# A change to a kernel

A Trainium2 kernel in raw Bass. Each change is traced through the code before it is run; then its result is given, and at the end why.

## The inputs

From the reference program:

~~~python
D_MODEL = 1024
BATCH = 1
SEQ = 256
DEPTH = 1
D_MIX = D_MODEL
D_CONV = D_MIX // 2
CONV_GROUPS = 8
CONV_GROUP_DIM = D_CONV // CONV_GROUPS
CONV_WIDTH = 3
GDN_HEADS = 4
GDN_HEAD_DIM = (D_MIX - D_CONV) // GDN_HEADS
GDN_WIDTH = GDN_HEADS * GDN_HEAD_DIM
GDN_CONV_WIDTH = 4
GDN_CHUNK = 64
D_FF = 2816
NORM_EPS = 1e-6
D_IN_PROJ = 3 * D_CONV + 4 * GDN_WIDTH + 2 * GDN_HEADS
CONV_DIM = 1024
CONV_KERNEL = 31
N_HEADS = 8
QK_NOPE_DIM = 128
QK_ROPE_DIM = 64
V_HEAD_DIM = 128
Q_LORA_RANK = 384
KV_LORA_RANK = 256
ROPE_THETA = 10000.0
Q_BLOCK = 128
D_FF_2 = 4 * D_MODEL
N_BRANCHES = 2
EPS = 1e-6
IN_WIDTHS = (2 * CONV_DIM, Q_LORA_RANK, KV_LORA_RANK, QK_ROPE_DIM, N_BRANCHES * D_MODEL)
IN_DIM = sum(IN_WIDTHS)
IN_SPLIT = tuple(int(v) for v in np.cumsum(IN_WIDTHS)[:-1])
_drawn_inputs = setup_inputs
def setup_inputs(seed=0):
    out = dict(first_inputs(seed))
    for name, value in second_inputs(seed + 1).items():
        if name != "x":
            out[name + "_2"] = value
    return out
def setup_inputs(seed=0):
    import zlib
    import numpy as np
    out = dict(_drawn_inputs(seed))
    spreads = {}
    factors = {'gdn_A_log': 3.783,
     'gdn_dt_bias': 8.0,
     'gdn_out_norm': 3.848,
     'ffn2_norm': 3.378,
     'b_ada_2': 3.886,
     'g_pre_mix_2': 7.503,
     'g_post_mix_2': 8.0,
     'g_pre_mlp_2': 8.0,
     'g_post_mlp_2': 8.0,
     'conv_b_2': 52.902,
     'conv_norm_g_2': 7.974,
     'conv_norm_b_2': 64.0,
     'q_norm_g_2': 8.0,
     'kv_norm_g_2': 8.0}
    for name, (base, spread) in spreads.items():
        noise = np.random.default_rng([zlib.crc32(name.encode()), seed]).standard_normal(out[name].shape)
        drawn = base * np.exp(spread * noise) if base else spread * noise
        out[name] = __import__('jax').numpy.asarray(drawn.astype(out[name].dtype))
    for name, factor in factors.items():
        out[name] = (out[name] * factor).astype(out[name].dtype)
    return out
~~~

## The kernel

This version passes the check below. Parts that the changes do not touch are left out, as marked.

~~~python
from contextlib import ExitStack
import numpy as np
import concourse.bass as bass
from concourse import mybir
F32 = mybir.dt.float32
F32R = mybir.dt.float32r
BF16 = mybir.dt.bfloat16
I32 = mybir.dt.int32
ACT = mybir.ActivationFunctionType
ALU = mybir.AluOpType
AX_X = mybir.AxisListType.X
P = 128
T = 256
D = 1024
KT = D // P
# ... lines 16 to 21 left out
CH = 128
# ... lines 23 to 25 left out
TAPS = 31
PAD = TAPS - 1
NH = 8
NOPE = 128
ROPE = 64
# ... lines 31 to 36 left out
GATE_AT_HEAD = {2: ("gate_a", 0), 4: ("gate_a", 1), 6: ("gate_a", 2), 8: ("gate_a", 3)}
N_VEC = 21
ATT_SCALE = float((NOPE + ROPE) ** -0.5)
SLOTS = 3
# ... lines 41 to 64 left out
STAGE_ROWS = tuple(_rows)
def constants():
# ... lines 67 to 72 left out
    swap = np.zeros((P, P))
# ... lines 74 to 161 left out
        _n += _count
PLAN = slab_plan()
SLAB_OF = {entry: s for s, entry in enumerate(PLAN)}
FIRST = {}
for _s, (_phase, _step) in enumerate(PLAN):
# ... lines 167 to 173 stand in the diff
def slab_dmas(s):
    phase, step = PLAN[s]
    if phase == "mix" and step == MIX_AB:
        return 2
    if phase == "lat" and step == 2:
# ... lines 179 to 188 left out
        self.engine, self.semaphore, self.n = engine, semaphore, 0
# ... lines 190 to 201 left out
def two_blocks(nc, a):
    with ExitStack() as ctx:
# ... lines 204 to 212 left out
        xh = sb("xh", [P, KT, T], F32R)
        xl = sb("xl", [P, KT, T], F32R)
# ... lines 215 to 225 left out
        hid = sb("hid", [P, 4, 2 * T])
# ... lines 227 to 232 left out
        yh = sb("yh", [P, KT, T], F32R)
        yl = sb("yl", [P, KT, T], F32R)
# ... lines 235 to 239 left out
        ps = [ctx.enter_context(nc.psum_tensor(f"ps{i}", [P, 512], F32)) for i in range(8)]
        def const(name, width, rows=P):
            return con[0:rows, C[name]:C[name] + width]
        ident, ones = const("ident", P), const("ones", P)
        eps = const("eps", 1)
        def col(name, t, rows=P):
            g, r = VECS[name]
            return vec[0:rows, g * P + r + t:g * P + r + t + 1]
        def tap(k, t):
            r = k * KT + t
            return vec[:, (2 + r // 124) * P + r % 124:(2 + r // 124) * P + r % 124 + 1]
        def pair(ap):
            return ap.rearrange("p (m t) -> p m t", m=2)
        def spread(ap, n):
            return ap.unsqueeze(1).to_broadcast([ap.shape[0], n, ap.shape[1]])
# ... lines 255 to 291 left out
        UW = T + PAD
        upad = tiles(w2(KT * UW), KT)
        conv = tiles(w2(2048), KT)
# ... lines 295 to 299 left out
        qr_raw = tiles(w_qr[:, 0:1024], 4)
# ... lines 301 to 304 left out
        kr = w2(T)
        cosines = w2(T)
        sines = w2(T)
# ... lines 308 to 311 left out
        ln_squares = tiles(w_qr, KT)
        upad_out = w_qr.rearrange("p (a n) -> p a n", a=2)
        score = [hid[:, n, 0:3 * P] for n in range(2)]
        prob = [hid[:, 2 + n, 0:3 * P] for n in range(2)]
# ... lines 316 to 321 stand in the diff
            if name not in named:
                named[name] = sem("s_" + name)
            return named[name]
        def at(name, count):
            return S(name), count + SHARED.get(name, (name, 0))[1]
# ... lines 327 to 329 left out
        taken = sem("taken")
# ... lines 331 to 340 left out
        def _(sp):
# ... lines 342 to 347 left out
            def wide(s, slot_of, w, c0):
                free(s)
                sp.dma_start(slot(slot_of, KT), rows[w][:, :, bass.ds(c0, 256)]).then_inc(slot_loaded[slot_of % SLOTS], 16)
# ... lines 351 to 377 left out
            for n, c0 in enumerate(MIX_COL):
                s = FIRST["mix"] + n
                if n == MIX_AB:
                    free(s)
                    dst = raw[:, s % SLOTS, 0:KT * P].rearrange("p (k m) -> p k m", k=KT)
# ... lines 383 to 397 left out
            for s in range(FIRST["glu"], FIRST["mlp_in"]):
# ... lines 399 to 411 left out
                elif phase == "uq":
                    free(s)
                    for k in range(3):
                        dst = slot(s, 3)[:, k, :]
                        if n < 2:
                            dst, src = dst.rearrange("p (h c) -> p h c", h=4), uq[:, k, 4 * n:4 * n + 4, 0:NOPE]
                        else:
                            dst, src = dst.rearrange("p (h c) -> p h c", h=NH), uq[:, k, :, NOPE:NOPE + ROPE]
                        sp.dma_start(dst, src).then_inc(slot_loaded[s % SLOTS], 16)
                else:
                    free(s)
                    for k in range(2):
                        dst = slot(s, 2)[:, k, :].rearrange("p (h c) -> p h c", h=NH)
                        sp.dma_start(dst, ukv[:, k, :, n * P:(n + 1) * P]).then_inc(slot_loaded[s % SLOTS], 16)
# ... lines 426 to 439 left out
        def _(pool):
# ... lines 441 to 475 left out
            for k in range(3):
                for t in range(4):
                    dst = cc if k == 0 else g_row
                    ins = pool.tensor_scalar(dst[:, t, :], mpad[:, t, k:k + T], col("conv_short_w", 4 * k + t), 0.0, ALU.mult,
# ... lines 480 to 494 left out
            pool.memset(upad[:, :, 0:PAD], 0.0).then_inc(S("upads"), 1)
# ... lines 496 to 507 left out
            for dst, quarter, shift in ((sines, 0.0, 0.0), (cosines, 0.25, float(np.float32(np.pi / 2)))):
# ... lines 509 to 517 left out
                ins = pool.tensor_scalar(dst, dst, -lim, 0.0, ALU.max, ALU.add)
# ... lines 519 to 523 left out
            for group in POOL_TILES:
                pool.wait_ge(*at("glu", group[-1] // 2 + 1))
                sums = conv[:, group[0]:group[-1] + 1, :]
                for k in range(TAPS):
                    for n, t in enumerate(group):
                        if k == 0:
                            ins = pool.tensor_scalar(conv[:, t, :], upad[:, t, 0:T], tap(0, t), col("conv_b_2", t), ALU.mult,
                                                     ALU.add)
                        else:
                            ins = pool.tensor_scalar(tap_mem[:, n, :], upad[:, t, k:k + T], tap(k, t), 0.0, ALU.mult, ALU.add)
                    ps_(ins)
                    ps_.sync()
                    if k:
                        ins = pool.tensor_tensor(sums, sums, tap_mem[:, :, :], ALU.add)
# ... lines 538 to 548 left out
        def _(act):
# ... lines 550 to 560 left out
            def norm_in(n, ready, gain):
                for t in range(KT):
                    if t % 2 == 0:
                        act.wait_ge(*at(ready, t // 2 + 1))
                    act.activation(xh[:, t, :], resid[:, t, :], ACT.Copy, scale=col(gain, t)).then_inc(S(n + "_xh"), 1)
            def root(n, src, dst, width):
                act.wait_ge(*at(n + "_stat", 1))
                act.activation(dst, src, ACT.Sqrt, scale=1.0 / width, bias=eps[0:dst.shape[0], :]).then_inc(S(n + "_std"), 1)
            def ffn(name):
                s0 = FIRST[name + "_gate"]
                def silu(count):
                    act.wait_ge(*at(name + "_gate", count))
                    act.activation(hid[:, 1, :], hid[:, 0, :], ACT.Silu).then_inc(S(name + "_silu"), 1)
                def round_hidden(count):
                    act.wait_ge(*at(name + "_h", count))
                    act.activation(fh[:, :, :], pair(hid[:, 3, :]), ACT.Copy).then_inc(S(name + "_fh"), 1)
# ... lines 577 to 650 left out
            for n in range(2):
                act.wait_ge(*at("g_spread", n + 1))
                act.activation(g_row[:, 2 * n:2 * n + 2, :], pair(ps[n][:, :]), ACT.Copy).then_inc(S("g_row"), 1)
# ... lines 654 to 668 left out
            for u in range(UNITS):
                dst = k_dec[:, u * P:(u + 1) * P] if u < 4 else k_be[:, (u - 4) * P:(u - 3) * P]
# ... lines 671 to 674 left out
            with act.Fori(0, LEVELS - 1) as i:
                act.wait_ge(*at("inv_x", i * 2 + 2))
                act.activation(x_mat[:, 512:1024], ps[1][:, :], ACT.Copy).then_inc(S("inv_xa"), 1)
            act.wait_ge(*at("w_mm", 1))
            act.activation(x_mat[:, 0:512], ps[1][:, :], ACT.Copy).then_inc(S("w_t"), 1)
            root("short", ps[6][0:8, 0:T], small[0:8, 6, :], 64)
            act.wait_ge(*at("s_mm", 1))
            act.activation(state, ps[2][:, :], ACT.Copy).then_inc(S("state"), 1)
            act.wait_ge(*at("o_mm", 1))
            act.activation(o_t[:, :, 0:CH], tiles(ps[3][:, :], 4), ACT.Copy).then_inc(S("o_t"), 1)
            cast(s0 + 13 + 3)
            act.wait_ge(*at("o_mm", 2))
            act.activation(o_t[:, :, CH:2 * CH], tiles(ps[2][:, :], 4), ACT.Copy).then_inc(S("o_t"), 1)
# ... lines 688 to 690 left out
            for n in range(2):
                act.wait_ge(*at("short_out", n + 1))
                act.wait_ge(taken, FIRST["mix_out"])
                act.activation(xh[:, 2 * n:2 * n + 2, :], cb[:, 2 * n:2 * n + 2, :], ACT.Copy).then_inc(S("mo_xh"), 1)
# ... lines 695 to 698 left out
            for n in range(2):
                act.wait_ge(*at("gdn_out", n + 1))
                act.activation(xh[:, 4 + 2 * n:6 + 2 * n, :], o_t[:, 2 * n:2 * n + 2, :], ACT.Copy).then_inc(S("mo_xh"), 1)
# ... lines 702 to 706 left out
            for t in range(KT):
                act.wait_ge(*at("ffn2_resid", t // 2 + 1))
                act.activation(qn[:, t, :], resid[:, t, :], ACT.Square, scale=col("final_norm", t)).then_inc(S("fg_sq"), 1)
            root("f", ps[6][:, 0:T], std[:, :], D)
            act.wait_ge(*at("m2", 1))
            act.activation(kr, kr_raw, ACT.Sqrt, scale=1.0 / D, bias=eps).then_inc(S("g_std"), 1)
            for t in range(KT):
                act.wait_ge(*at("h_f", t + 1))
                act.activation(xh[:, t, :], kn[:, t, :], ACT.Identity, bias=ada[:, t:t + 1]).then_inc(S("h_xh"), 1)
            for n in range(4):
# ... lines 717 to 721 left out
                act.activation(hid[:, 0, :], ps[5 + 2 * (n % 2)][:, :], ACT.Sigmoid).then_inc(S("glu_sig"), 1)
                cast(s + 4)
            act.wait_ge(*at("angles", 1))
            act.activation(sines, sines, ACT.Sin).then_inc(S("rope_tables"), 1)
            act.activation(cosines, cosines, ACT.Sin).then_inc(S("rope_tables"), 1)
            s = FIRST["lat"]
            for n in range(3):
                cast(s + n + 3)
                act.wait_ge(taken, s + n + 1)
                bank = ps[4 + n % 2]
                if n < 2:
                    act.activation(lat[:, 2 * n:2 * n + 2, :], pair(bank[:, :]), ACT.Copy).then_inc(S("lat"), 1)
                else:
                    act.activation(lat[:, 4, :], bank[:, 0:T], ACT.Copy).then_inc(S("lat"), 1)
                    act.activation(kr_raw, bank[:, T:2 * T], ACT.Copy).then_inc(S("lat"), 1)
            act.wait_ge(*at("lat", 4))
            act.activation(lat_sq, lat[:, :, :], ACT.Square).then_inc(S("lat_sq"), 1)
            def gate_logits(phase, n, bank):
                s = SLAB_OF[phase, n]
                cast(s + 3)
                act.wait_ge(taken, s + 1)
                act.activation(gate_mem[phase][:, 2 * n:2 * n + 2, :], pair(bank[:, :]), ACT.Copy).then_inc(S("logits"), 1)
            gate_logits("gate_b", 0, ps[5])
            act.wait_ge(*at("lat_stat", 1))
            act.activation(hid[:, 0, 0:T], ps[6][:, 0:T], ACT.Sqrt, scale=1.0 / Q_LAT, bias=eps).then_inc(S("lat_std"), 1)
            act.activation(hid[:, 0, T:2 * T], ps[6][:, T:2 * T], ACT.Sqrt, scale=1.0 / KV_LAT, bias=eps).then_inc(S("lat_std"), 1)
            for t in range(5):
                act.wait_ge(*at("lat_n", 1))
                gain = col("q_norm_g_2", t) if t < 3 else col("kv_norm_g_2", t - 3)
                act.activation(yh[:, t, :], lat[:, t, :], ACT.Copy, scale=gain).then_inc(S("lat_yh"), 1)
            gate_logits("gate_b", 1, ps[4])
            gate_logits("gate_b", 2, ps[5])
            for n in range(3):
                s = FIRST["uq"] + n
                cast(s + 3)
# ... lines 757 to 763 stand in the diff
            for b, bank in enumerate(KEY_BANKS):
                act.activation(kn[:, 2 * b:2 * b + 2, :], pair(ps[bank][:, :]), ACT.Copy).then_inc(S("k"), 1)
            cast(s + 4)
            act.wait_ge(taken, s + 2)
            act.wait_ge(*at("lat_yl", 5))
            for b, bank in enumerate(VALUE_BANKS):
                act.activation(v[:, b // 2, (b % 2) * 512:(b % 2 + 1) * 512], ps[bank][:, :], ACT.Copy).then_inc(S("v"), 1)
            def attn_exp(h):
# ... lines 772 to 774 left out
                for qt in range(2):
                    w = (qt + 1) * P
                    o = qt * P
                    act.activation(prob[h % 2][:, o:o + w], score[h % 2][:, o:o + w], ACT.Exp,
                                   scale=ATT_SCALE, bias=att_col[:, 8 * (h % 2) + 2 + qt:8 * (h % 2) + 3 + qt],
                                   accum_out=att_col[:, 8 * (h % 2) + 4 + qt:8 * (h % 2) + 5 + qt]).then_inc(S("att_exp"), 1)
            def attn_scale(h):
                c = 8 * (h % 2)
                act.wait_ge(*at("att_inv", h + 1))
                st(act.activation(prob[h % 2][:, 0:P], prob[h % 2][:, 0:P], ACT.Copy, scale=att_col[:, c + 6:c + 7]))
                act.activation(prob[h % 2][:, P:3 * P], prob[h % 2][:, P:3 * P], ACT.Copy, scale=att_col[:, c + 7:c + 8])\
# ... lines 786 to 804 stand in the diff
                    attn_out(h - 2)
                if h + 1 < NH:
                    attn_exp(h + 1)
            for b in range(4):
                act.wait_ge(*at("ln_cen", b + 1))
                act.activation(ln_squares[:, 2 * b:2 * b + 2, :], conv[:, 2 * b:2 * b + 2, :], ACT.Square).then_inc(S("ln_sq"), 1)
            act.wait_ge(*at("logits", 8))
            act.activation(gate_mem["gate_b"], gate_mem["gate_b"], ACT.Sigmoid).then_inc(S("gates"), 1)
            act.activation(gate_mem["gate_a"], gate_mem["gate_a"], ACT.Sigmoid).then_inc(S("gates"), 1)
            s = FIRST["attn_out"]
# ... lines 815 to 817 left out
            for t in range(KT):
                act.wait_ge(*at("ln_n", t // 2 + 1))
                act.activation(conv[:, t, :], conv[:, t, :], ACT.Silu, scale=col("conv_norm_g_2", t),
                               bias=col("conv_norm_b_2", t)).then_inc(S("ln_silu"), 1)
                act.wait_ge(*at("ln_silu", t + 1))
                act.activation(xh[:, t, :], conv[:, t, :], ACT.Copy).then_inc(S("c_xh"), 1)
# ... lines 824 to 826 left out
            for n in range(4):
                cast(FIRST["conv_out"] + n + 3)
                act.wait_ge(*at("mixed", n + 1))
                act.activation(yh[:, 2 * n:2 * n + 2, :], kn[:, 2 * n:2 * n + 2, :], ACT.Copy).then_inc(S("w_yh"), 1)
            for n in range(4):
                s = FIRST["w_out"] + n
                act.wait_ge(taken, s + 1)
                act.activation(conv[:, 2 * n:2 * n + 2, :], pair(ps[4 + n % 2][:, :]), ACT.Copy).then_inc(S("y"), 1)
                act.wait_ge(*at("y", n + 1))
                act.activation(v_sq[:, 2 * n:2 * n + 2, :], conv[:, 2 * n:2 * n + 2, :], ACT.Square).then_inc(S("y_sq"), 1)
# ... lines 837 to 844 left out
            for t in range(KT):
                act.wait_ge(*at("h2_f", t + 1))
                act.activation(xh[:, t, :], qn[:, t, :], ACT.Identity, bias=ada[:, 24 + t:25 + t]).then_inc(S("h2_xh"), 1)
            s0 = FIRST["mlp_in"]
            def square(count):
                act.wait_ge(*at("mlp_relu", count))
                act.activation(fh[:, :, :], pair(hid[:, 0, :]), ACT.Square).then_inc(S("mlp_fh"), 1)
# ... lines 852 to 868 left out
            for n in range(4):
                act.wait_ge(*at("z_bank", n + 1))
                act.activation(v_sq[:, 2 * n:2 * n + 2, :], pair(ps[n][:, :]), ACT.Square).then_inc(S("z_sq"), 1)
# ... lines 872 to 877 left out
        def _(dve):
            st = Steps(dve, s_vstep)
            def sub(s):
                n = slab_floats(s)
                dve.wait_ge(high_done, s + 1)
                dve.tensor_tensor(wl[:, s % SLOTS, 0:n], raw[:, s % SLOTS, 0:n], wh[:, s % SLOTS, 0:n].bitcast(F32),
                                  ALU.subtract).then_inc(low_done, 1)
            def sub_in_loop(s, i, per):
                dve.wait_ge(high_done, i * per + (s + 1))
                dve.tensor_tensor(wl[:, s % SLOTS, :], raw[:, s % SLOTS, :], wh[:, s % SLOTS, :].bitcast(F32),
                                  ALU.subtract).then_inc(low_done, 1)
            def norm_in(n, gain):
                for t in range(KT):
                    dve.wait_ge(*at(n + "_xh", t + 1))
                    dve.scalar_tensor_tensor(xl[:, t, :], resid[:, t, :], col(gain, t), xh[:, t, :].bitcast(F32),
                                             ALU.mult, ALU.subtract).then_inc(S(n + "_xl"), 1)
            def inverse(n, dst, src):
                dve.wait_ge(*at(n + "_std", 1))
                dve.reciprocal(dst, src).then_inc(S(n + "_rstd"), 1)
# ... lines 897 to 899 left out
            def ffn(name, n):
                s0 = FIRST[name + "_gate"]
                def gate(s, count):
                    dve.wait_ge(taken, s + 1)
                    scaled(pair(hid[:, 0, :]), ps[4]).then_inc(S(name + "_gate"), 1)
                def up(s, count):
                    dve.wait_ge(taken, s + 1)
                    scaled(pair(hid[:, 2, :]), ps[5]).then_inc(S(name + "_up"), 1)
                def hidden(count):
                    dve.wait_ge(*at(name + "_silu", count))
                    dve.wait_ge(*at(name + "_up", count))
                    dve.tensor_tensor(hid[:, 3, :], hid[:, 1, :], hid[:, 2, :], ALU.mult).then_inc(S(name + "_h"), 1)
# ... lines 912 to 917 left out
                if name == "ffn1":
                    dve.wait_ge(*at("vec_turned", 2))
                    for g in range(4):
                        ins = dve.tensor_copy(vec[:, g * P:g * P + STAGE_ROWS[g]], ps[1][:, g * P:g * P + STAGE_ROWS[g]])
                    ins.then_inc(S("vec"), 1)
# ... lines 923 to 944 left out
            for b in range(4):
                dve.tensor_copy(resid[:, 2 * b:2 * b + 2, :], pair(ps[4 + b][:, :])).then_inc(S("x_in"), 1)
# ... lines 947 to 963 left out
            def evac(n, dst):
                dve.wait_ge(taken, s0 + n + 1)
                scaled(dst, ps[4 + n % 2]).then_inc(S("mix_evac"), 1)
                dve.wait_ge(*at("mix_evac", n + 1))
            for n in range(6):
                evac(n, qkvp[:, 2 * n:2 * n + 2, 3:3 + T])
                for k in range(4):
                    for t in (2 * n, 2 * n + 1):
                        if k == 0:
                            ins = dve.tensor_scalar(qkv[:, t, :], qkvp[:, t, 0:T], col("gdn_conv_w", t), None, ALU.mult)
                        else:
                            ins = dve.scalar_tensor_tensor(qkv[:, t, :], qkvp[:, t, k:k + T], col("gdn_conv_w", 12 * k + t),
                                                           qkv[:, t, :], ALU.mult, ALU.add)
                        if k == 3:
                            ins.then_inc(S("conv4_done"), 1)
# ... lines 979 to 1033 left out
            for u in range(UNITS):
                c, h = u // HEADS, u % HEADS
                ins = dve.tensor_scalar(dt_mat[:, u * P:(u + 1) * P], g_row[:, h, c * CH:(c + 1) * CH], cols[:, u:u + 1], 0.0,
                                        ALU.subtract, ALU.min)
            st(ins)
            dve.tensor_tensor(cols[:, 24:28], g_row[:, :, CH - 1], cols[:, 0:4], ALU.subtract).then_inc(S("dt_diff"), 1)
# ... lines 1040 to 1053 left out
            for b in range(2):
                dve.wait_ge(*at("at_mm", b + 1))
                ins = dve.tensor_tensor(at_mat[:, b * 512:(b + 1) * 512], ps[b][:, :], dt_mat[:, b * 512:(b + 1) * 512], ALU.mult)
            ins.then_inc(S("at_done"), 1)
# ... lines 1058 to 1067 left out
            for b in range(2):
                dve.tensor_tensor(tiles(tt_mat[:, b * 512:(b + 1) * 512], 4), spread(ident, 4),
                                  tiles(b_mat[:, b * 512:(b + 1) * 512], 4), ALU.subtract).then_inc(S("inv_t"), 1)
# ... lines 1071 to 1077 left out
            def level(i, last=False):
# ... lines 1079 to 1084 left out
                for b in range(2):
                    for n, m in enumerate((t_mat, tt_mat)):
# ... lines 1087 to 1089 left out
                        dve.tensor_tensor(m[:, b * 512:(b + 1) * 512], m[:, b * 512:(b + 1) * 512], ps[2 + b + 2 * n][:, :],
                                          ALU.subtract).then_inc(S("inv_t"), 1)
# ... lines 1092 to 1101 left out
            for b in range(2):
                dve.wait_ge(*at("short_spread", b + 1))
                bank = ps[(6, 0)[b]]
                for t in (2 * b, 2 * b + 1):
                    ins = dve.scalar_tensor_tensor(cb[:, t, :], cc[:, t, :], col("conv_out_norm", t),
                                                   bank[:, (t % 2) * T:(t % 2 + 1) * T], ALU.mult, ALU.mult)
                ins.then_inc(S("short_out"), 1)
            evac(14, gz[:, 2:4, :])
            for b in range(2):
                dve.wait_ge(*at("mo_xh", b + 1))
                dve.tensor_tensor(xl[:, 2 * b:2 * b + 2, :], cb[:, 2 * b:2 * b + 2, :], xh[:, 2 * b:2 * b + 2, :].bitcast(F32),
                                  ALU.subtract).then_inc(S("mo_xl"), 1)
# ... lines 1114 to 1123 left out
            for b in range(2):
                dve.wait_ge(*at("mo_xh", b + 3))
                dve.tensor_tensor(xl[:, 4 + 2 * b:6 + 2 * b, :], o_t[:, 2 * b:2 * b + 2, :],
                                  xh[:, 4 + 2 * b:6 + 2 * b, :].bitcast(F32), ALU.subtract).then_inc(S("mo_xl"), 1)
# ... lines 1128 to 1137 left out
            for t in range(KT):
# ... lines 1139 to 1142 left out
                dve.tensor_scalar(resid[:, t, :], resid[:, t, :], col("final_norm", t), None, ALU.mult).then_inc(S("x2_scaled"), 1)
# ... lines 1144 to 1160 left out
            inverse("g", hid[:, 0, 0:T], kr)
            st(dve.tensor_tensor(hid[:, 0, 0:T], hid[:, 0, 0:T], rstd[:, :], ALU.mult))
            st.sync()
            dve.wait_ge(*at("x2_scaled", KT))
            for n in range(KT + 2):
                if n < KT:
                    dve.scalar_tensor_tensor(kn[:, n, :], resid[:, n, :], mods[:, 0, n:n + 1], hid[:, 0, 0:T], ALU.mult,
# ... lines 1168 to 1172 left out
                dve.scalar_tensor_tensor(xl[:, t, :], kn[:, t, :], ada[:, t:t + 1], xh[:, t, :].bitcast(F32), ALU.add,
                                         ALU.subtract).then_inc(S("h_xl"), 1)
            st(dve.tensor_tensor(resid[:, :, :], resid[:, :, :], spread(rstd[:, :], KT), ALU.mult))
            dve.wait_ge(*at("upads", 1))
            taps_left = [(group, k) for group in DVE_TILES for k in range(TAPS)]
            def convolve(n):
                for _ in range(min(n, len(taps_left))):
# ... lines 1180 to 1189 stand in the diff
            for n in range(4):
                s = FIRST["glu"] + 2 * n
                sub(s + 3)
                dve.wait_ge(*at("glu_sig", n + 1))
                dve.tensor_tensor(upad[:, 2 * n:2 * n + 2, PAD:PAD + T], pair(ps[4 + 2 * (n % 2)][:, :]), pair(hid[:, 0, :]),
# ... lines 1195 to 1203 left out
            sub(SLAB_OF["gate_b", 0] + 3)
            convolve(1)
            dve.wait_ge(*at("lat_std", 2))
            st(dve.reciprocal(hid[:, 1, :], hid[:, 0, :]))
            st.sync()
            st(dve.tensor_tensor(lat[:, 0:3, :], lat[:, 0:3, :], spread(hid[:, 1, 0:T], 3), ALU.mult))
            dve.tensor_tensor(lat[:, 3:5, :], lat[:, 3:5, :], spread(hid[:, 1, T:2 * T], 2), ALU.mult).then_inc(S("lat_n"), 1)
            dve.wait_ge(*at("lat_n", 1))
            for t in range(5):
                gain = col("q_norm_g_2", t) if t < 3 else col("kv_norm_g_2", t - 3)
                dve.wait_ge(*at("lat_yh", t + 1))
                dve.scalar_tensor_tensor(yl[:, t, :], lat[:, t, :], gain, yh[:, t, :].bitcast(F32), ALU.mult, ALU.subtract)\
# ... lines 1216 to 1219 left out
            st(dve.tensor_tensor(kr, kr_raw, cosines, ALU.mult))
            st(dve.tensor_tensor(hid[:, 2, 0:T], ps[7][:, 0:T], sines, ALU.mult))
            st.sync()
            dve.tensor_tensor(kr, kr, hid[:, 2, 0:T], ALU.add).then_inc(S("kr"), 1)
            sub(SLAB_OF["gate_b", 1] + 3)
            sub(SLAB_OF["gate_b", 2] + 3)
            for n in range(3):
                sub(FIRST["uq"] + n + 3)
                convolve(3)
            sub(FIRST["ukv"] + 3)
            convolve(3)
            dve.wait_ge(*at("q", 6))
# ... lines 1232 to 1238 stand in the diff
            sub(FIRST["ukv"] + 4)
            def attn_max(h):
                c = 8 * (h % 2)
                dve.wait_ge(*at("att_s", h + 1))
                st(dve.tensor_tensor(score[h % 2], ps[h % 2][:, 0:3 * P], const("causal", 3 * P), ALU.add))
# ... lines 1244 to 1248 left out
                    .then_inc(S("att_max"), 1)
            def attn_norm(h):
                c = 8 * (h % 2)
                dve.wait_ge(*at("att_exp", 2 * (h + 1)))
# ... lines 1253 to 1259 stand in the diff
                st(dve.tensor_scalar(rstd[:, :], ps[0][:, 0:T], 1.0 / D, None, ALU.mult))
                st.sync()
                for b in range(4):
                    dve.tensor_tensor(conv[:, 2 * b:2 * b + 2, :], conv[:, 2 * b:2 * b + 2, :], spread(rstd[:, :], 2),
                                      ALU.subtract).then_inc(S("ln_cen"), 1)
            sub(SLAB_OF["gate_b", 3] + 3)
            attn_max(0)
            for h in range(NH + 3):
# ... lines 1268 to 1273 left out
                if h < NH - 1:
                    convolve(5 if h in GATE_AT_HEAD else 4)
                if h == NH - 1:
                    convolve(2 * TAPS)
# ... lines 1278 to 1281 left out
                if h in GATE_AT_HEAD:
                    sub(SLAB_OF[GATE_AT_HEAD[h]] + 3)
            def mix_b(n):
                dve.wait_ge(taken, FIRST["attn_out"] + n + 1)
                dve.wait_ge(*at("gates", 2))
                dve.tensor_tensor(kn[:, 2 * n:2 * n + 2, :], pair(ps[4 + n % 2][:, :]), gate_mem["gate_b"][:, 2 * n:2 * n + 2, :],
                                  ALU.mult).then_inc(S("mixed_b"), 1)
# ... lines 1289 to 1299 left out
            for t in range(KT):
                dve.wait_ge(*at("c_xh", t + 1))
                dve.tensor_tensor(xl[:, t, :], conv[:, t, :], xh[:, t, :].bitcast(F32), ALU.subtract).then_inc(S("c_xl"), 1)
# ... lines 1303 to 1307 left out
            def low_mixed(n):
                dve.wait_ge(*at("w_yh", n + 1))
                dve.tensor_tensor(yl[:, 2 * n:2 * n + 2, :], kn[:, 2 * n:2 * n + 2, :], yh[:, 2 * n:2 * n + 2, :].bitcast(F32),
                                  ALU.subtract).then_inc(S("w_yl"), 1)
            for n in range(4):
# ... lines 1313 to 1317 left out
                dve.wait_ge(*at("mixed_b", 4))
# ... lines 1319 to 1327 left out
            def gained(n, src, gain, done):
                for t in (2 * n, 2 * n + 1):
                    ins = dve.tensor_scalar(qn[:, t, :], src(t), mods[:, gain, t:t + 1], None, ALU.mult)
                ins.then_inc(S(done), 1)
# ... lines 1332 to 1346 left out
            for n in range(KT + 2):
# ... lines 1348 to 1354 left out
                dve.scalar_tensor_tensor(xl[:, t, :], qn[:, t, :], ada[:, 24 + t:25 + t], xh[:, t, :].bitcast(F32), ALU.add,
                                         ALU.subtract).then_inc(S("h2_xl"), 1)
            sub(FIRST["w_out"] + 3 + 3)
            s0 = FIRST["mlp_in"]
            def relu(s):
                dve.wait_ge(taken, s + 1)
                dve.tensor_scalar(hid[:, 0, :], ps[4][:, :], 0.0, None, ALU.max).then_inc(S("mlp_relu"), 1)
            def rest(count):
                dve.wait_ge(*at("mlp_relu", count))
                dve.tensor_tensor(hid[:, 1, :], hid[:, 0, :], hid[:, 0, :], ALU.mult).then_inc(S("mlp_sq"), 1)
# ... lines 1365 to 1392 left out
        def _(pe):
            def wide(s, bank, x, y, tile_ready=None, tile_base=0, slab=None, m_tiles=2, inputs=range(KT)):
                slab = s if slab is None else slab
                pe.wait_ge(low_done, s + 1)
                n = KT * P * m_tiles
                h, l = (w[:, slab % SLOTS, 0:n].rearrange("p (k m) -> p k m", k=KT) for w in (wh, wl))
                for m in range(m_tiles):
                    for k in inputs:
                        if tile_ready is not None and m == 0:
                            pe.wait_ge(*at(tile_ready, tile_base(k)))
                        for j, (w, r) in enumerate(((h, x), (h, y), (l, x))):
                            mm = pe.matmul(bank[:, m * T:(m + 1) * T], w[:, k, m * P:(m + 1) * P], r[:, k, :],
                                           start=(m == 0 and k == 0 and j == 0), stop=(k == KT - 1 and j == 2),
                                           skip_group_check=True)
                if inputs[-1] == KT - 1:
                    mm.then_inc(taken, 1)
# ... lines 1409 to 1429 left out
            def one(k):
# ... lines 1431 to 1621 left out
            for n in range(4):
# ... lines 1623 to 1625 left out
                wide(s, ps[4 + 2 * (n % 2)], xh, xl, "h_xl" if n == 0 else None, one)
                wide(s + 1, ps[5 + 2 * (n % 2)], xh, xl)
            s = FIRST["lat"]
            pe.wait_ge(*at("glu", 3))
            for n in range(3):
                if n == 2:
                    pe.wait_ge(*at("lat", 1))
                wide(s + n, ps[4 + n % 2], xh, xl)
            pe.wait_ge(*at("lat", 2))
            wide(SLAB_OF["gate_b", 0], ps[5], xh, xl)
# ... lines 1636 to 1643 left out
            swap = const("swap", P)
            pe.matmul(ps[7][:, 0:T], swap, kr_raw, start=True, stop=True).then_inc(S("kr_swap"), 1)
            wide(SLAB_OF["gate_b", 1], ps[4], xh, xl)
            pe.wait_ge(*at("logits", 1))
            wide(SLAB_OF["gate_b", 2], ps[5], xh, xl)
# ... lines 1649 to 1654 stand in the diff
                for m in range(4):
                    for k in range(3):
# ... lines 1657 to 1671 stand in the diff
                    for j, (w, r) in enumerate(((h, yh), (h, yl), (l, yh))):
                        mm = pe.matmul(ps[KEY_BANKS[m // 2]][:, (m % 2) * T:(m % 2 + 1) * T], w[:, k, m * P:(m + 1) * P],
                                       r[:, 3 + k, :], start=(m % 2 == 0 and k == 0 and j == 0), stop=(k == 1 and j == 2),
                                       skip_group_check=True)
# ... lines 1676 to 1688 stand in the diff
                                       start=(k == 0 and j == 0), stop=(k == 1 and j == 2), skip_group_check=True)
            mm.then_inc(taken, 1)
            def scores(h):
                if h >= 2:
                    pe.wait_ge(*at("att_max", h - 1))
                bank, off = ps[h % 2], ROPE * (h % 2)
                for qt in range(2):
                    out = bank[:, qt * P:qt * P + (qt + 1) * P]
                    n = (qt + 1) * P
                    pe.matmul(out, qn[:, h, qt * P:(qt + 1) * P], kn[:, h, 0:n], start=(qt == 0), stop=False, skip_group_check=True)
                    mm = pe.matmul(out, qr[off:off + ROPE, h // 2, qt * P:(qt + 1) * P], kr[off:off + ROPE, 0:n], start=False,
                                   stop=True, skip_group_check=True)
# ... lines 1701 to 1722 stand in the diff
            for h in range(NH + 2):
                if h + 1 < NH:
                    scores(h + 1)
# ... lines 1726 to 1733 stand in the diff
                    weigh(h - 2)
                if h == NH:
                    pe.wait_ge(*at("conv_done", 1))
                    for k in range(KT):
                        mm = pe.matmul(ps[0][:, 0:T], ones, conv[:, k, :], start=(k == 0), stop=(k == KT - 1),
                                       skip_group_check=True)
                    mm.then_inc(S("ln_mean"), 1)
            def four(phase, x, y, freed, first=None, base=one, start_free=None, between=None):
                for n in range(4):
                    if n < 2 and start_free:
                        pe.wait_ge(*at(*start_free[n]))
                    if n >= 2:
                        pe.wait_ge(*at(freed, n - 1))
                    wide(FIRST[phase] + n, ps[4 + n % 2], x, y, first if n == 0 else None, base)
                    if between:
                        between(n)
            def norm_sums(n):
# ... lines 1751 to 1757 stand in the diff
                    pe.wait_ge(*at("y_sq", b + 1))
                    for k in (2 * b, 2 * b + 1):
                        mm = pe.matmul(ps[6][:, 0:T], ones, v_sq[:, k, :], start=(k == 0), stop=(k == KT - 1),
                                       skip_group_check=True)
                if n == 3:
                    mm.then_inc(S("y_stat"), 1)
            pe.wait_ge(*at("ln_rstd", 1))
            four("w_out", yh, yl, "y", "w_yl", lambda k: k // 2 + 1, start_free=(("mixed", 3), ("mixed", 4)), between=y_sums)
# ... lines 1766 to 1769 left out
            wide(s0, ps[4], xh, xl, "h2_xl", one)
            with pe.Fori(0, (MLP_STEPS - 1) // SLOTS) as i:
                for r in range(SLOTS):
                    s = s0 + 1 + 2 * r
                    pe.wait_ge(*at("mlp_relu", i * 3 + (r + 1)))
                    wide(i * 6 + s, ps[4], xh, xl, slab=s)
# ... lines 1776 to 1810 left out
~~~

## The check

Each version is built for the chip and then run in the instruction-level simulator with its race detector on. The run must end, and the outputs must be finite and agree with the reference within bounds. A version can fail by a data race, a semaphore race, a deadlock, NaN or inf, wrong values, a read of memory that it has not written, or a refusal by the build. The simulator fills memory that was never written with NaN and refuses most reads of bytes that still belong to an earlier tile.

## Change 1, to the kernel above

~~~diff
--- before.py
+++ after.py
@@ -167,7 +167,9 @@
     FIRST.setdefault(_phase, _s)
 N_SLABS = len(PLAN)
 MIX_COL = [1536, 1792, 2048, 2304, 2560, 2816, -1, 512, 768, 1024, 1280, 0, 256, 3072, 3328]
-KEY_BANKS, VALUE_BANKS = (0, 1, 6, 7), (4, 5, 0, 1)
+QUERY_BANKS = ((0, 1), (6, 7), (4, 5))
+KEY_BANKS, VALUE_BANKS = (6, 7, 0, 1), (6, 7, 0, 1)
+CONV_BANK = {2: (2, 0), 3: (2, 1), 4: (3, 0), 5: (3, 1)}
 MIX_AB = 6
 OUT_ORDER = ((0, 0), (0, 1), (1, 0), (1, 1))
 ADA_AFTER = (4, 8, 12, 14)
@@ -316,6 +318,11 @@
         prob_t = [pt_mem[:, n * 3 * P:(n + 1) * 3 * P] for n in range(2)]
         gate_mem = {"gate_b": tiles(con[:, N_CONST_BOTH:N_CONST_BOTH + KT * T], KT), "gate_a": qn}
         assert used["w1"] <= 17600 and used["w2"] <= 13560, used
+        def head_out(h):
+            return ps[(4, 7)[h % 2]][:, 0:T]
+        def conv_sum(t):
+            bank, half = CONV_BANK[t]
+            return ps[bank][:, half * T:(half + 1) * T]
         named = {}
         def S(name):
             name = SHARED.get(name, (name, 0))[0]
@@ -757,7 +764,7 @@
                 act.wait_ge(taken, s + 1)
                 dst = qn[:, 4 * n:4 * n + 4, :] if n < 2 else qr_raw[:, :, :]
                 for b in range(2):
-                    act.activation(dst[:, 2 * b:2 * b + 2, :], pair(ps[2 * n + b][:, :]), ACT.Copy).then_inc(S("q"), 1)
+                    act.activation(dst[:, 2 * b:2 * b + 2, :], pair(ps[QUERY_BANKS[n][b]][:, :]), ACT.Copy).then_inc(S("q"), 1)
             s = FIRST["ukv"]
             cast(s + 3)
             act.wait_ge(taken, s + 1)
@@ -786,19 +793,19 @@
                     .then_inc(S("att_norm"), 1)
             def attn_probs(h):
                 act.wait_ge(*at("att_turned", h + 1))
-                act.activation(prob_t[h % 2], ps[2 + h % 2][:, 0:3 * P], ACT.Copy).then_inc(S("att_pt"), 1)
+                act.activation(prob_t[h % 2], ps[6][:, 0:3 * P], ACT.Copy).then_inc(S("att_pt"), 1)
             def attn_out(h):
                 act.wait_ge(*at("att_o", h + 1))
                 if h == 0:
                     act.wait_ge(taken, FIRST["ukv"] + 2)
-                act.activation(yh[:, h, :], ps[4 + h % 2][:, 0:T], ACT.Copy).then_inc(S("o_yh"), 1)
-            gate_logits("gate_b", 3, ps[7])
+                act.activation(yh[:, h, :], head_out(h), ACT.Copy).then_inc(S("o_yh"), 1)
+            gate_logits("gate_b", 3, ps[6])
             attn_exp(0)
             for h in range(NH + 2):
                 if h < NH:
                     attn_scale(h)
                 if h in GATE_AT_HEAD:
-                    gate_logits(*GATE_AT_HEAD[h], ps[6 + GATE_AT_HEAD[h][1] % 2])
+                    gate_logits(*GATE_AT_HEAD[h], ps[5])
                 if 1 <= h <= NH:
                     attn_probs(h - 1)
                 if h >= 2:
@@ -1180,10 +1187,11 @@
                     group, k = taps_left.pop(0)
                     for t in group:
                         if k == 0:
-                            ins = dve.tensor_scalar(conv[:, t, :], upad[:, t, 0:T], tap(0, t), col("conv_b_2", t),
+                            ins = dve.tensor_scalar(conv_sum(t), upad[:, t, 0:T], tap(0, t), col("conv_b_2", t),
                                                     ALU.mult, ALU.add)
                         else:
-                            ins = dve.scalar_tensor_tensor(conv[:, t, :], upad[:, t, k:k + T], tap(k, t), conv[:, t, :],
+                            dst = conv_sum(t) if k < TAPS - 1 else conv[:, t, :]
+                            ins = dve.scalar_tensor_tensor(dst, upad[:, t, k:k + T], tap(k, t), conv_sum(t),
                                                            ALU.mult, ALU.add)
                     st(ins)
                     st.sync()
@@ -1232,7 +1240,7 @@
             st(dve.tensor_tensor(qr[:, :, :], qr_raw[:, :, :], spread(cosines, 4), ALU.mult))
             for b in range(2):
                 dve.wait_ge(*at("q_swap", b + 1))
-                st(dve.tensor_tensor(pair(hid[:, 2 + b, :]), pair(ps[2 + b][:, :]), spread(sines, 2), ALU.mult))
+                st(dve.tensor_tensor(pair(hid[:, 2 + b, :]), pair(ps[4 + b][:, :]), spread(sines, 2), ALU.mult))
             st.sync()
             dve.tensor_tensor(qr[:, :, :], qr[:, :, :], tiles(hid[:, 2:4, :].rearrange("p a t -> p (a t)"), 4), ALU.add)\
                 .then_inc(S("qr"), 1)
@@ -1253,7 +1261,7 @@
                 dve.reciprocal(att_col[:, c + 6:c + 8], att_col[:, c + 4:c + 6]).then_inc(S("att_inv"), 1)
             def attn_rest(h):
                 dve.wait_ge(*at("o_yh", h + 1))
-                dve.tensor_tensor(yl[:, h, :], ps[4 + h % 2][:, 0:T], yh[:, h, :].bitcast(F32), ALU.subtract)\
+                dve.tensor_tensor(yl[:, h, :], head_out(h), yh[:, h, :].bitcast(F32), ALU.subtract)\
                     .then_inc(S("o_yl"), 1)
             def centre():
                 dve.wait_ge(*at("ln_mean", 1))
@@ -1649,6 +1657,8 @@
             for n in range(3):
                 s = FIRST["uq"] + n
                 pe.wait_ge(low_done, s + 1)
+                if n == 1:
+                    pe.wait_ge(*at("kr", 1))
                 if n == 2:
                     pe.wait_ge(*at("logits", 3))
                 h, l = (w[:, s % SLOTS, 0:1536].rearrange("p (k m) -> p k m", k=3) for w in (wh, wl))
@@ -1657,15 +1667,14 @@
                         if n == 0 and m == 0:
                             pe.wait_ge(*at("lat_yl", k + 1))
                         for j, (w, r) in enumerate(((h, yh), (h, yl), (l, yh))):
-                            mm = pe.matmul(ps[2 * n + m // 2][:, (m % 2) * T:(m % 2 + 1) * T], w[:, k, m * P:(m + 1) * P],
+                            mm = pe.matmul(ps[QUERY_BANKS[n][m // 2]][:, (m % 2) * T:(m % 2 + 1) * T], w[:, k, m * P:(m + 1) * P],
                                            r[:, k, :], start=(m % 2 == 0 and k == 0 and j == 0), stop=(k == 2 and j == 2),
                                            skip_group_check=True)
                 mm.then_inc(taken, 1)
             s = FIRST["ukv"]
             pe.wait_ge(low_done, s + 1)
             pe.wait_ge(*at("lat_yl", 5))
-            pe.wait_ge(*at("q", 2))
-            pe.wait_ge(*at("kr", 1))
+            pe.wait_ge(*at("q", 4))
             h, l = (w[:, s % SLOTS, :].rearrange("p (k m) -> p k m", k=2) for w in (wh, wl))
             for m in range(NH):
                 for k in range(2):
@@ -1676,13 +1685,12 @@
             mm.then_inc(taken, 1)
             pe.wait_ge(*at("q", 6))
             for b in range(2):
-                pe.matmul(pair(ps[2 + b][:, :]), swap, qr_raw[:, 2 * b:2 * b + 2, :], start=True, stop=True).then_inc(S("q_swap"), 1)
+                pe.matmul(pair(ps[4 + b][:, :]), swap, qr_raw[:, 2 * b:2 * b + 2, :], start=True, stop=True).then_inc(S("q_swap"), 1)
             pe.wait_ge(low_done, s + 2)
             h, l = (w[:, (s + 1) % SLOTS, :].rearrange("p (k m) -> p k m", k=2) for w in (wh, wl))
             for b, bank in enumerate(VALUE_BANKS):
                 tk, half = b // 2, b % 2
-                if b == 2:
-                    pe.wait_ge(*at("k", 2))
+                pe.wait_ge(*at("k", b + 1))
                 for k in range(2):
                     for j, (w, r) in enumerate(((h, yh), (h, yl), (l, yh))):
                         mm = pe.matmul(ps[bank][:, :], r[:, 3 + k, tk * P:(tk + 1) * P], w[:, k, half * 512:(half + 1) * 512],
@@ -1701,22 +1709,24 @@
                 mm.then_inc(S("att_s"), 1)
             def turn(h):
                 pe.wait_ge(*at("att_norm", h + 1))
-                if h >= 2:
-                    pe.wait_ge(*at("att_pt", h - 1))
+                if h == 0:
+                    pe.wait_ge(*at("logits", 4))
+                if h:
+                    pe.wait_ge(*at("att_pt", h))
                 for j in range(3):
-                    mm = pe.transpose(ps[2 + h % 2][:, j * P:(j + 1) * P], prob[h % 2][:, j * P:(j + 1) * P], ident)
+                    mm = pe.transpose(ps[6][:, j * P:(j + 1) * P], prob[h % 2][:, j * P:(j + 1) * P], ident)
                 mm.then_inc(S("att_turned"), 1)
             def weigh(h):
                 pe.wait_ge(*at("att_pt", h + 1))
                 if h >= 2:
                     pe.wait_ge(*at("o_yl", h - 1))
-                bank = ps[4 + h % 2]
+                bank = head_out(h)
                 pe.matmul(bank[:, 0:T], v[:, 0, h * P:(h + 1) * P], prob_t[h % 2][:, 0:T], start=True, stop=False,
                           skip_group_check=True)
                 pe.matmul(bank[:, P:T], v[:, 1, h * P:(h + 1) * P], prob_t[h % 2][:, T:T + P], start=False, stop=True,
                           skip_group_check=True).then_inc(S("att_o"), 1)
-            pe.wait_ge(*at("k", 4))
-            wide(SLAB_OF["gate_b", 3], ps[7], xh, xl)
+            pe.wait_ge(*at("v", 1))
+            wide(SLAB_OF["gate_b", 3], ps[6], xh, xl)
             pe.wait_ge(*at("v", 4))
             pe.wait_ge(*at("qr", 1))
             scores(0)
@@ -1726,8 +1736,8 @@
                 if h in GATE_AT_HEAD:
                     n = GATE_AT_HEAD[h][1]
                     if n:
-                        pe.wait_ge(*at("logits", 3 + n))
-                    wide(SLAB_OF[GATE_AT_HEAD[h]], ps[6 + GATE_AT_HEAD[h][1] % 2], xh, xl)
+                        pe.wait_ge(*at("logits", 4 + n))
+                    wide(SLAB_OF[GATE_AT_HEAD[h]], ps[5], xh, xl)
                 if 1 <= h <= NH:
                     turn(h - 1)
                 if h >= 2:
@@ -1751,7 +1761,7 @@
                 if n == 0:
                     pe.wait_ge(*at("att_max", NH))
                     column_sums("ln", lambda k: ln_squares[:, k, :], KT, ps[1][:, 0:T], ("ln_sq", 1), by_pair=True)
-            four("attn_out", yh, yl, "mixed_b", "o_yl", one, start_free=(("o_yl", 7), ("o_yl", 8)), between=norm_sums)
+            four("attn_out", yh, yl, "mixed_b", "o_yl", one, start_free=(("o_yl", 7), ("logits", 8)), between=norm_sums)
             four("conv_out", xh, xl, "mixed", "c_xl", one, start_free=(("mixed_b", 3), ("mixed_b", 4)))
             def y_sums(n):
                 for b in ((), (0,), (1,), (2, 3))[n]:
~~~

### Trace

1. Hunks, in order.
- Constants: `QUERY_BANKS` is ((0,1),(6,7),(4,5)), `KEY_BANKS` and `VALUE_BANKS` are both (6,7,0,1), and `CONV_BANK` puts tiles 2..5 in halves of banks 2 and 3.
- Helpers: `head_out(h)` is bank 4 or 7, and `conv_sum(t)` is a 256-column half.
- ACT: q reads move; probabilities are read from bank 6; head outputs use `head_out`; gate_b 3 is in bank 6 and all gate_a in bank 5.
- DVE: taps 0..29 sum in PSUM and tap 30 writes `conv`; the query swap is read from banks 4 and 5; `attn_rest` uses `head_out`.
- PE: `kr` wait moved to uq n=1; keys wait q 4; q_swap goes to banks 4 and 5; values wait `k` b+1.
- PE, attention: `turn` uses bank 6 with new waits; `weigh` uses `head_out`; gate_b 3 waits v 1; gate_a waits logits 4+n; `attn_out` n=1 waits logits 8.

2. Queries. n=0 keeps banks 0 and 1. n=1 formerly wrote 2 and 3 and now writes 6 and 7. Is the latent statistic in ps[6] still being read? ACT reads both halves with increments of `lat_std`. DVE waits lat_std 2, makes `lat_n`, ACT makes `lat_yh`, DVE makes `lat_yl`, and PE waits lat_yl 1..3 in n=0. The reads are therefore complete before n=1. Bank 7 holds `kr_swap`; its reader is `ps[7][:, 0:T]` times `sines`, then `st.sync()`, then the add that increments `kr`. `if n == 1: pe.wait_ge(*at("kr", 1))` orders it. DVE reaches that add without any query result, so no cycle forms.

3. n=2 writes banks 4 and 5, the same banks as the old `2 * n + m // 2`. Gate_b 1 is in 4 and gate_b 2 in 5; `logits` 3 covers both evacuations. ACT reads with `QUERY_BANKS[n][b]`, matching PE's `QUERY_BANKS[n][m // 2]`.

4. Keys. m=0,1 go to bank 6, m=2,3 to 7, m=4,5 to 0, m=6,7 to 1. The earlier readers are q 1,2 (banks 0,1) and q 3,4 (banks 6,7). The wait q 4 covers all four. ACT's copies for n=0 and n=1 wait `taken` for those slabs only, and PE has already finished them, so the stronger wait can be met. The removed `kr` wait was moved earlier on the same queue, so `scores` still follows it.

5. Query swap. PE waits q 6, when ACT has finished reading banks 4 and 5, then writes them with start=True. DVE waits `q_swap` b+1 and reads `ps[4 + b]`. PE later waits `qr` 1 before `scores(0)`, so any `weigh` on bank 4 or gate on bank 5 follows these reads. Between those points PE uses only 6, 7, 0, 1 for values and 6 for gate_b 3. No overlap.

6. Values. For b=0..3 the banks are 6,7,0,1, and `k` 1..4 counts the evacuation of the same list position. Could PE and ACT wait on each other? ACT waits taken s+1, set at the end of the key matmuls, then copies all four banks. Its later `cast(s + 4)` and `taken, s + 2` need the values only afterwards. Closed. ACT reads values by `enumerate(VALUE_BANKS)`, so v 1 frees 6, v 2 frees 7, and v 4 frees all.

7. Gate_b 3 in bank 6 waits v 1, which is bank 6's value evacuation. It formerly waited k 4, which the value loop now includes at b=3. ACT reads ps[6] in `gate_logits("gate_b", 3, ps[6])`. Scores in banks 0 and 1 wait v 4.

8. Turns in a single bank. `turn(0)`, in PE trip h=1, waits att_norm 1 and logits 4. ACT does gate_b 3 before `attn_exp(0)`, so logits 4 arrives earlier. `turn(1)` waits att_pt 1, made by `attn_probs(0)` in ACT trip 1. Does ACT trip 1 need a later PE action? `attn_scale(1)` needs exp and reciprocal of head 1, whose scores PE issued in trip 0; `attn_probs(0)` needs `turn(0)`. Both are earlier. Middle trip h=4: PE issues scores 5, gate_a 1, then `turn(3)` waiting att_norm 4 and att_pt 3; ACT's `attn_probs(2)` is in its trip 3. Last: `turn(7)` at h=8 waits att_pt 7, made in ACT trip 7. No cycle, and no bank-6 write meets a read.

9. Head outputs. Heads 0,2,4,6 use bank 4 and 1,3,5,7 bank 7. `weigh(h)` with h>=2 waits o_yl h-1, the DVE read of head h-2, the same bank. That DVE read follows `o_yh`, so the ACT and DVE reads do not collide. `weigh(1)` in bank 7 follows v 4. The slice `bank[:, 0:T]` of a 256-column view is in bounds, as is `bank[:, P:T]`.

10. Gate_a in bank 5. Head 2, n=0: the former reader was the q_swap read, closed by `qr` 1. n=1 waits logits 5, which is four gate_b plus gate_a 0; n=3 waits 7. At h=8 PE waits 7, set in ACT trip 6. Then `attn_out` n=0 uses bank 4 with o_yl 7, head 6's last read. n=1 uses bank 5 with logits 8, gate_a 3's read. Does dropping o_yl 8 lose an input order? `first="o_yl"` waits `one(k)` for each k in n=0. Closed.

11. Convolution. `scalar_tensor_tensor` takes `upad` from SBUF and `conv_sum` from PSUM, so there is one PSUM tensor input, and the tap scalar is SBUF. The Trainium skill's PSUM page allows VectorE one PSUM tensor input and 4-byte writes. 256 columns per tile fit half a 512-column bank. k=0 writes the whole half before k=1 reads it; `st(ins)` and `st.sync()` separate taps. Tap 30 writes `conv[:, t, :]`, so the later consumers find the sum in SBUF under the old name. The last trip, `convolve(2 * TAPS)`, drains the list.

12. Does any engine touch banks 2 and 3 meanwhile? The printed GLU uses 4..7, latents 4 and 5, gates 4, 5 and 6, kr 7, queries and values 0,1,4..7, turns 6. Every former printed user of 2 and 3 (query n=1, q_swap, turn, their ACT and DVE reads) has been moved. LayerNorm sums use 0 and 1; `y_sums` uses 6, after `weigh(7)` has waited att_pt 8. The later `z_bank` use follows the convolution. Bits of PSUM do not matter for the sums in banks 2 and 3, since VectorE writes do not use them and PE's next matmul in each of these banks has a start.

13. `DVE_TILES` is left out. If it held a tile outside 2..5, `CONV_BANK[t]` would fail; nothing printed shows that. Two groups' worth, `2 * TAPS`, fits the four keys taken as pairs. The last release of banks 2 and 3 before the GLU also lies in omitted lines.

14. Weighing: no fault is met on the printed lines. The riskiest new access is the long-lived DVE sum in banks 2 and 3; it closes because `turn` and its reader now name `ps[6]`, and the q_swap lines name `ps[4 + b]`. The next riskiest, query n=1 into bank 7, is closed by the `kr` wait. The forecast is a pass, with residual doubt from the omitted tile list and earlier bank use.

Verdict before the run: it passes the check (chance of passing: 85 in 100).

### Result

The version passed the check. It also gave the right result on a Trainium2 chip.

## Why change 1 passed

A near version failed with a data race:

~~~text
PsumBankConflict: PSUM bank conflict (core 0): PE WRITE(ps4) and the earlier Activation READ(ps4) both use PSUM bank 4, partitions 0-31, and nothing orders them: the earlier instruction is Activation instruction #331 and engine PE is only synchronized with Activation instructions through #330.
Prior Instruction I-1443 : ACT Activation wait:S[taken]>=104 out=[dt.float32r@yh_set:[[2048, 128], [1, 256]]] in=[dt.float32@ps4_set:[[512, 128], [1, 256]], 0, 1, 0] func=ActivationFunctionType.Copy  update:S[s_y_high]++1
[cut]
~~~

From that version to this one:

~~~diff
--- before.py
+++ after.py
@@ -320,5 +320,5 @@
         assert used["w1"] <= 17600 and used["w2"] <= 13560, used
         def head_out(h):
-            return ps[4][:, (h % 2) * T:(h % 2 + 1) * T]
+            return ps[(4, 7)[h % 2]][:, 0:T]
         def conv_sum(t):
             bank, half = CONV_BANK[t]
@@ -794,5 +794,5 @@
             def attn_probs(h):
                 act.wait_ge(*at("att_turned", h + 1))
-                act.activation(prob_t[h % 2], ps[6 + h % 2][:, 0:3 * P], ACT.Copy).then_inc(S("att_pt"), 1)
+                act.activation(prob_t[h % 2], ps[6][:, 0:3 * P], ACT.Copy).then_inc(S("att_pt"), 1)
             def attn_out(h):
                 act.wait_ge(*at("att_o", h + 1))
@@ -1712,8 +1712,8 @@
                 if h == 0:
                     pe.wait_ge(*at("logits", 4))
-                if h >= 2:
-                    pe.wait_ge(*at("att_pt", h - 1))
+                if h:
+                    pe.wait_ge(*at("att_pt", h))
                 for j in range(3):
-                    mm = pe.transpose(ps[6 + h % 2][:, j * P:(j + 1) * P], prob[h % 2][:, j * P:(j + 1) * P], ident)
+                    mm = pe.transpose(ps[6][:, j * P:(j + 1) * P], prob[h % 2][:, j * P:(j + 1) * P], ident)
                 mm.then_inc(S("att_turned"), 1)
             def weigh(h):
@@ -1762,5 +1762,5 @@
                     pe.wait_ge(*at("att_max", NH))
                     column_sums("ln", lambda k: ln_squares[:, k, :], KT, ps[1][:, 0:T], ("ln_sq", 1), by_pair=True)
-            four("attn_out", yh, yl, "mixed_b", "o_yl", one, start_free=(("o_yl", 8), ("logits", 8)), between=norm_sums)
+            four("attn_out", yh, yl, "mixed_b", "o_yl", one, start_free=(("o_yl", 7), ("logits", 8)), between=norm_sums)
             four("conv_out", xh, xl, "mixed", "c_xl", one, start_free=(("mixed_b", 3), ("mixed_b", 4)))
             def y_sums(n):
~~~

The easiest place to break is the head output. In the near version `head_out` was `ps[4][:, (h % 2) * T:(h % 2 + 1) * T]`, so heads 0 and 1 shared bank 4 in different columns.

`weigh(1)` waits only `att_pt` 2, because its `o_yl` wait is under `if h >= 2`. In ACT trip 2, `attn_probs(1)` is issued before `attn_out(0)`, so `att_pt` 2 does not cover head 0's copy out of ps4. The message fits: the ACT read of ps4 is #331, PE is synchronized through #330, and `S[taken]>=104` matches the wait that only `if h == 0` adds. The PE write's instruction is not printed, but `weigh(1)` is the first printed PE write to ps4 after head 0's, and every later one comes after a wait on `o_yl`.

The rule is the message's (same bank, nothing orders them) and the PSUM page's: different engines on one bank and quadrant collide even at disjoint columns.

Now `ps[(4, 7)[h % 2]][:, 0:T]` puts head 1 in bank 7. Bank 4 is next written by `weigh(2)`, which waits `o_yl` 1; `attn_rest(0)` makes that after waiting `o_yh` 1, so both reads are done. Bank 7 is free for this because turns use `ps[6]` alone, with `att_pt` h waited before every `turn(h)` after the first. The passing version also ran right on the chip; no chip run of the near one is shown.

The trace in hindsight. Step 9 decided it: alternate heads in banks 4 and 7, `o_yl` h-1 before reuse, and `v` 4 before bank 7's first head. Step 8 gave the single turn bank that makes room.

Step 12 is too wide as worded: not "Every former printed user of 2 and 3" was moved. `act.activation(state, ps[2][:, :], ACT.Copy)`, the `o_t` copies from ps[3] and ps[2], and the inverse's `ps[2 + b + 2 * n]` remain; they come earlier in the program.

Steps 11 and 13 rested on the left-out `DVE_TILES`: `convolve(2 * TAPS)` takes at most 62 entries, so the drain was a guess. Step 11's "The last trip" is also wrong as worded: that call is under `if h == NH - 1`, trip 7 of a DVE loop over `range(NH + 3)`. The pass settles for the run program the doubts about `CONV_BANK[t]` keys and the earlier release of banks 2 and 3.

To carry over. When outputs of successive heads are placed in PSUM, check by bank and not by column that the next matmul waits for the previous head's evacuation, including the first heads that skip the reuse wait; a wait on an earlier ACT instruction does not cover a later one.
